# A change to a kernel

A Trainium2 kernel in Tile for eight cores. Each change is traced through the code before it is run; then its result is given, and at the end why.

## The inputs

From the reference program:

~~~python
D_MODEL = 1024
BATCH = 1
SEQ = 512
DEPTH = 1
N_META = 16
N_HEADS = 8
N_KV_HEADS = 2
HEAD_DIM = 128
Q_PER_KV = N_HEADS // N_KV_HEADS
ATTN_WIDTH = N_HEADS * HEAD_DIM
KV_WIDTH = N_KV_HEADS * HEAD_DIM
WINDOW = 128
BLOCK = 128
LRU_WIDTH = D_MODEL
LRU_BLOCKS = 8
LRU_BLOCK_DIM = LRU_WIDTH // LRU_BLOCKS
CONV_WIDTH = 4
LRU_C = 8.0
N_GROUPS = 4
EXPERTS_PER_GROUP = 4
N_EXPERTS = N_GROUPS * EXPERTS_PER_GROUP
TOP_K = 2
EXPERT_FF = 512
N_BRANCHES = 2
IN_WIDTH = ATTN_WIDTH + 2 * KV_WIDTH + 2 * LRU_WIDTH + N_BRANCHES * D_MODEL
IN_SPLITS = (ATTN_WIDTH, ATTN_WIDTH + KV_WIDTH, ATTN_WIDTH + 2 * KV_WIDTH,
             ATTN_WIDTH + 2 * KV_WIDTH + LRU_WIDTH, ATTN_WIDTH + 2 * KV_WIDTH + 2 * LRU_WIDTH)
EPS = 1e-6
NEG_INF = -1e30
kernel_name = 'hybrid_rglru_swa_hmoe_encoder_block'
~~~

The reference program's inputs, by name, type and shape, before any split over the cores:

~~~text
x: bfloat16 [1, 512, 1024]
meta_tokens: bfloat16 [16, 1024]
norm_mix_g: bfloat16 [1, 1024]
w_in: bfloat16 [1, 1024, 5632]
conv_w: bfloat16 [1, 4, 1024]
conv_b: bfloat16 [1, 1024]
lru_w_a: bfloat16 [1, 2, 8, 128, 128]
lru_b_a: bfloat16 [1, 2, 1024]
lru_w_x: bfloat16 [1, 2, 8, 128, 128]
lru_b_x: bfloat16 [1, 2, 1024]
lru_lambda: bfloat16 [1, 2, 1024]
attn_sink: bfloat16 [1, 8]
w_attn_branch: bfloat16 [1, 1024, 1024]
w_rec_branch: bfloat16 [1, 1024, 1024]
w_out: bfloat16 [1, 1024, 1024]
norm_ffn_g: bfloat16 [1, 1024]
w_group: bfloat16 [1, 1024, 4]
b_group: bfloat16 [1, 4]
w_router: bfloat16 [1, 1024, 16]
b_router: bfloat16 [1, 16]
moe_w_gate: bfloat16 [1, 16, 1024, 512]
moe_w_up: bfloat16 [1, 16, 1024, 512]
moe_w_down: bfloat16 [1, 16, 512, 1024]
final_norm_g: bfloat16 [1024]
~~~

## The kernel

This version passes the check below. Parts that the changes do not touch are left out, as marked.

~~~python
import numpy as np
from concourse import mybir
import concourse.bass as bass
from concourse.libnrt import PhysicalAddress
from concourse.replica_groups import get_dma_mask_from_physical, logical_to_physical_core_id
FP = mybir.dt.float32
BF = mybir.dt.bfloat16
AF = mybir.ActivationFunctionType
OP = mybir.AluOpType
AX = mybir.AxisListType
CORES = ("core_a", "core_b", "hbm")
NCORE = 8
D = 1024
KT = 8
T = 528
META = 16
REAL = 512
OWN = 64
EPS = 1e-6
NF = 12
def input_shard_spec():
    return {
        "conv_w": (None, None, CORES),
        "conv_b": (None, CORES),
        "lru_w_a": (None, None, CORES, None, None),
        "lru_w_x": (None, None, CORES, None, None),
        "lru_b_a": (None, None, CORES),
        "lru_b_x": (None, None, CORES),
        "lru_lambda": (None, None, CORES),
        "attn_sink": (None, CORES),
        "moe_w_gate": (None, CORES, None, None),
        "moe_w_up": (None, CORES, None, None),
        "moe_w_down": (None, CORES, None, None),
    }
def _const_table():
    p = np.arange(128)
    tri = (p[:, None] < p[None, :]).astype(np.float64)
    sel = (p[:, None] % 16 == np.arange(16)[None, :]).astype(np.float64)
    tab = np.concatenate([tri, sel], axis=1)
    import ml_dtypes
    return tab.astype(ml_dtypes.bfloat16)
def kernel(tc, ins, outs):
    nc = tc.nc
    out = outs[0]
    x, meta, w_in = ins["x"], ins["meta_tokens"], ins["w_in"]
    const_dram = nc.inline_tensor(_const_table(), name="consts")
    slope_dram = nc.inline_tensor(
        np.repeat(-np.exp2(-(np.arange(8, dtype=np.float32) + 1.0))[:, None], 128, axis=1).astype(np.float32),
        name="slopes")
    pid = nc.sync.partition_id()
    pid_v = nc.vector.partition_id()
    pid_p = nc.gpsimd.partition_id()
    with (
        tc.sbuf_pool(name="sb", bufs=1) as sb,
        tc.psum_pool(name="ps2", bufs=2) as ps2,
        tc.psum_pool(name="ps1", bufs=4) as ps1,
    ):
        def S(shape, dt, name, tag=None, bufs=None):
            if tag is None:
                return sb.tile(shape, dt, name=name)
            return sb.tile(shape, dt, name=name, tag=tag, bufs=bufs)
        def F(shape, dt, name):
            return S(shape, dt, name, tag="f", bufs=NF)
        def P1(shape, dt=FP):
            return ps1.tile(shape, dt, name="bank")
        def P2():
            return ps2.tile([128, 2, 512], FP, name="bank2")
        xb = S([128, 8, D], BF, "xb")
        dA, dB = xb[:, 0, :], xb[:, 1, :]
        dA = dA.rearrange("p (r c t) -> p r c t", r=8, c=2)
        dB = dB.rearrange("p (r c t) -> p r c t", r=8, c=2)
        dG = xb[:, 2:4, :].bitcast(FP).rearrange("p h (r c t) -> p (h r) c t", r=4, c=2)
        nall = xb[:, 4:8, :]
        gall = S([128, 4, 17], FP, "gall")
        wall = S([128, 4, 16], FP, "wall")
        cdk = S([128, 8, REAL], BF, "cdk")
        kvall = cdk[:]
        groups = [list(range(NCORE))]
        with tc.collective(
            replica_groups=groups, sems=13,
            shared_outs=[t[:] for t in (xb, gall, wall, cdk)],
        ) as cc:
            def send(dst, src, sem, **pattern):
                inc = cc.remote_dma_broadcast_einops(dst[:], src[:], remote_sem=sem, **pattern)
                cc.wait_inc(sem, inc, acquire=[dst[:]])
            TO_OWNER = "R (S b) a f -> S (R b) a f"
            def send_cols(dst, src, sem):
                send(dst.rearrange("p r c t -> p r (c t)"), src.rearrange("p r c t -> p r (c t)"), sem,
                     rearrange="R p S f -> S p R f")
            grp = pid // 4
            xall = S([128, 4, D], BF, "xall", "xx", 1)
            mt = S([META, D], BF, "meta", "f", NF)
            nc.scalar.dma_start(out=mt[:], in_=meta[:, :])
            vg = S([8, 128], BF, "vg")
            nc.scalar.dma_start(out=vg[:], in_=ins["norm_mix_g"][0, :].rearrange("(k p) -> k p", p=128))
            def xhalf(h):
                nc.sync.dma_start(out=xall[:, :, h * 512:(h + 1) * 512],
                                  in_=x[0, :, h * 512:(h + 1) * 512].rearrange("(i p) f -> p i f", p=128))
            xhalf(0)
            nslope = S([128, 1], FP, "nslope")
            nc.sync.dma_start(out=nslope[:], in_=slope_dram[bass.ds(pid, 1), :].rearrange("o p -> p o"))
            xhalf(1)
            xt = [xall[:, i, :] for i in range(4)]
            def wcols(name, col):
                t = S([128, KT, 128], BF, name, name, 1)
                nc.sync.dma_start(
                    out=t[:], in_=w_in[0, :, bass.ds(col, 128)].rearrange("(k p) n -> p k n", p=128))
                return t
            w_xr = wcols("w_xr", pid * 128 + 1536)
            mseg = S([128, 128], BF, "mseg")
            nc.sync.dma_start(out=mseg[:], in_=meta[:, :].rearrange("m (s f) -> (m s) f", f=128))
            w_k = wcols("w_k", grp * 128 + 1024)
            w_v = wcols("w_v", grp * 128 + 1280)
            lw = S([128, 4, 128], BF, "lw")
            for dr in range(2):
                nc.sync.dma_start(out=lw[:, 2 * dr, :], in_=ins["lru_w_a"][0, dr, 0, :, :])
                nc.sync.dma_start(out=lw[:, 2 * dr + 1, :], in_=ins["lru_w_x"][0, dr, 0, :, :])
            w_q = wcols("w_q", pid * 128)
            w_yr = wcols("w_yr", pid * 128 + 2560)
            w_g = S([128, KT, 2, 128], BF, "w_g")
            for c in range(2):
                nc.sync.dma_start(
                    out=w_g[:, :, c, :],
                    in_=w_in[0, :, bass.ds(pid * 128 + 3584 + 1024 * c, 128)].rearrange("(k p) n -> p k n", p=128))
            def wfull(name, src, after=None):
                t = S([128, KT, D], BF, name, "big", 3)
                if after is not None:
                    nc.vector.tensor_copy(t[0:1, 0, 0:1], after)
                nc.sync.dma_start(out=t[:], in_=src[0, :, :].rearrange("(k p) n -> p k n", p=128))
                return t
            vs = S([27, 128], BF, "vs")
            ct = S([128, 144], BF, "consts_sb")
            tri, sel = ct[:, 0:128], ct[:, 128:144]
            sinkb = S([128, 1], BF, "sinkb")
            wr = S([128, KT, 20], BF, "wr")
            bb = S([OWN, 20], BF, "bb")
            nc.sync.dma_start(out=ct[:], in_=const_dram[:, :])
            nc.sync.dma_start(out=wr[:, :, 0:4], in_=ins["w_group"][0, :, :].rearrange("(k p) n -> p k n", p=128))
            nc.sync.dma_start(out=wr[:, :, 4:20], in_=ins["w_router"][0, :, :].rearrange("(k p) n -> p k n", p=128))
            nc.sync.dma_start(out=bb[:, 0:4], in_=ins["b_group"][0:1, :].broadcast_to([OWN, 4]))
            nc.sync.dma_start(out=bb[:, 4:20], in_=ins["b_router"][0:1, :].broadcast_to([OWN, 16]))
            hres = S([OWN, D], BF, "hres")
            for a in range(4):
                nc.sync.dma_start(out=hres[16 * a:16 * a + 16, :], in_=x[0, bass.ds(pid * 16 + a * 128, 16), :])
            def wpart(t, src, ks, after=None):
                if after is not None:
                    nc.vector.tensor_copy(t[0:1, ks.start, 0:1], after)
                nc.sync.dma_start(out=t[:, ks, :], in_=src.rearrange("(k p) n -> p k n", p=128)[:, ks, :])
            Wr = S([128, KT, D], BF, "Wr", "big", 3)
            wpart(Wr, ins["w_rec_branch"][0, :, :], slice(0, 2))
            PE_, ACT_, DVE_, POOL_ = (mybir.EngineType.PE, mybir.EngineType.Activation, mybir.EngineType.DVE,
                                      mybir.EngineType.Pool)
            def warm(n, lhsT, rhs):
                pw = P1([128, 512])
                for _ in range(n):
                    nc.tensor.matmul(pw[:lhsT.shape[-1], :], lhsT, rhs, start=True, stop=True)
            def halves(ap):
                return ap.rearrange("p (j n) -> p j n", j=2)
            with tc.manual_schedule(engines={PE_, ACT_, DVE_, POOL_}):
                wide = S([128, 512], BF, "wide")
                nc.vector.memset(wide[:], 1.0)
                prime = S([128, 4], FP, "prime")
                nc.scalar.activation(prime[:, 0:1], wide[:, 0:1], AF.Square)
                identt = S([128, 128], BF, "ident")
                ident = identt[:]
                onesb = S([128, 128], BF, "onesb")
                nc.gpsimd.memset(onesb[:], 1.0)
                nc.gpsimd.affine_select(out=ident, in_=onesb[:], compare_op=OP.is_equal, fill=0.0,
                                        base=0, pattern=[[-1, 128]], channel_multiplier=1)
                ones = S([128, 128], FP, "ones")
                nc.gpsimd.memset(ones[:], 1.0)
                nhalf = S([128, 8], FP, "nhalf")
                nc.gpsimd.memset(nhalf[:], -0.5)
                epsb = S([128, 1], FP, "epsb")
                nc.gpsimd.memset(epsb[:], EPS)
                ss = S([128, 2, 8], FP, "ss")
                nc.gpsimd.memset(ss[:], 0.0)
                hot = S([10, 5, 128], BF, "hot")
                nc.gpsimd.memset(hot[:], 1.0)
                nc.gpsimd.affine_select(out=hot[:], in_=hot[:], compare_op=OP.is_ge, fill=0.0,
                                        base=0, pattern=[[-2, 5], [0, 128]], channel_multiplier=1)
                nc.gpsimd.affine_select(out=hot[:], in_=hot[:], compare_op=OP.is_ge, fill=0.0,
                                        base=1, pattern=[[2, 5], [0, 128]], channel_multiplier=-1)
                sel8 = S([128, META], FP, "sel8")
                nc.gpsimd.affine_select(out=sel8[:], in_=ones[:, 0:META], compare_op=OP.is_ge, fill=0.0,
                                        base=0, pattern=[[-8, META]], channel_multiplier=1)
                nc.gpsimd.affine_select(out=sel8[:], in_=sel8[:], compare_op=OP.is_ge, fill=0.0,
                                        base=7, pattern=[[8, META]], channel_multiplier=-1)
                idf = S([128, 128], FP, "idf")
                nc.gpsimd.tensor_copy(idf[:], ident)
                nc.gpsimd.dma_start(out=vs[0:4, :], in_=ins["conv_w"][0, :, :])
                nc.gpsimd.dma_start(out=vs[4:5, :], in_=ins["conv_b"][0:1, :])
                nc.gpsimd.dma_start(out=vs[5:7, :], in_=ins["lru_lambda"][0, :, :])
                nc.gpsimd.dma_start(out=vs[7:9, :], in_=ins["lru_b_a"][0, :, :])
                nc.gpsimd.dma_start(out=vs[9:11, :], in_=ins["lru_b_x"][0, :, :])
                nc.gpsimd.dma_start(out=vs[11:19, :], in_=ins["norm_ffn_g"][0, :].rearrange("(k p) -> k p", p=128))
                nc.gpsimd.dma_start(out=vs[19:27, :], in_=ins["final_norm_g"].rearrange("(k p) -> k p", p=128))
                nc.gpsimd.dma_start(out=sinkb[:], in_=ins["attn_sink"][0:1, 0:1].broadcast_to([128, 1]))
                xrp = S([128, T + 4], FP, "xrp")
                nc.gpsimd.memset(xrp[:, 0:2], 0.0)
                nc.gpsimd.memset(xrp[:, 2 + T:3 + T], 0.0)
                bi_i = F([128, 384], mybir.dt.int32, "bi_i")
                nc.gpsimd.iota(bi_i[:], pattern=[[-1, 384]], base=128, channel_multiplier=1)
                bias = S([128, 416], FP, "bias")
                nc.gpsimd.memset(bias[:, 0:16], 0.0)
                nc.gpsimd.memset(bias[:, 400:416], 0.0)
                bmid = bias[:, 16:400]
                nc.gpsimd.tensor_copy(bmid, bi_i[:])
                warm(6, wide[:, 0:128], wide[:])
                gT = S([128, KT], FP, "gT")
                pgv = P1([128, 128], BF)
                nc.tensor.transpose(pgv[:, 0:8], vg[:], ident[:8, :8])
                junk = F([128, D], BF, "junk")
                junk2 = F([128, D], BF, "junk2")
                msum = S([128, 1], FP, "msum")
                rinv = S([128, 8], FP, "rinv")
                sm = S([128, 27], FP, "sm")
                spt = S([128, 16], FP, "spt")
                g23 = sm[:, 11:27].rearrange("p (j k) -> p j k", j=2)
                lam = sm[:, 5:7]
                Rr = F([128, T], FP, "Rr")
                rinvT = S([10, 128], BF, "rinvT")
                rhl = S([128, 5, 2], BF, "rhl")
                nhl = S([128, 2, KT, T], BF, "nhl", "zz", 1)
                nh = [nhl[:, 0, k, :] for k in range(KT)]
                nl = [nhl[:, 1, k, :] for k in range(KT)]
                nown = S([128, 2, KT, 128 + META], BF, "nown", "nown", 1)
                j_p, j_v = pid_p % 4, pid_v % 4
                zx = P2()
                pr = P2()
                def half(i, h):
                    return xall[:, i, h * 512:(h + 1) * 512]
                def sq_act(i, h):
                    nc.scalar.activation(junk[:, 0:512], half(i, h), AF.Square, accum_out=ss[:, h, i:i + 1])
                def sq_dve(i, h):
                    nc.vector.scalar_tensor_tensor(junk2[:, 0:512], half(i, h), 1.0, half(i, h), op0=OP.mult, op1=OP.mult,
                                                   accum_out=ss[:, h, i:i + 1])
                pts = {}
                def trans(k):
                    pts[k] = P1([128, 512], BF)
                    for i in range(4):
                        nc.tensor.transpose(pts[k][:, i * 128:(i + 1) * 128], xt[i][:, k * 128:(k + 1) * 128], ident)
                def split(k):
                    split_h(k)
                    split_l(k)
                def split_h(k):
                    nc.scalar.activation(nh[k][:, META:T], pts[k][:], AF.Identity, scale=gT[:, k:k + 1])
                def split_l(k):
                    nc.vector.scalar_tensor_tensor(nl[k][:, META:T], pts[k][:], gT[:, k:k + 1], nh[k][:, META:T],
                                                   op0=OP.mult, op1=OP.subtract)
                def mm_x(k):
                    for src in (nh, nl):
                        for j in range(2):
                            nc.tensor.matmul(zx[:, j, 0:264], w_xr[:, k, :], src[k][:, j * 264:(j + 1) * 264],
                                             start=(k == 0 and src is nh), stop=(k == KT - 1 and src is nl))
                def own_copy(kk):
                    for c in range(2):
                        nc.gpsimd.tensor_copy(nown[:, c, kk, 0:128], nhl[:, c, kk, bass.ds(j_p * 128 + META, 128)])
                sq_dve(2, 0)
                nc.vector.tensor_copy(gT[:], pgv[:, 0:8])
                pmt = P1([128, KT, META], BF)
                for k in range(KT):
                    nc.tensor.transpose(pmt[:, k, :], mt[:, k * 128:(k + 1) * 128], ident[:META, :META])
                gm = S([128, KT, META], FP, "gm")
                nc.vector.tensor_tensor(gm[:], pmt[:], gT[:].rearrange("p (k o) -> p k o", o=1).broadcast_to([128, KT, META]),
                                        op=OP.mult)
                sq_act(0, 0)
                sq_dve(3, 0)
                trans(0)
                trans(1)
                trans(2)
                trans(3)
                split(0)
                split(1)
                nc.scalar.copy(nhl[:, 0, :, 0:META], gm[:])
                nc.vector.tensor_tensor(nhl[:, 1, :, 0:META], gm[:], nhl[:, 0, :, 0:META], op=OP.subtract)
                split(2)
                sq_act(1, 0)
                nc.scalar.activation(junk[:, 0:128], mseg[:], AF.Square, accum_out=msum[:])
                sq_dve(2, 1)
# ... lines 281 to 286 left out
                pms = P1([128, 128])
                nc.tensor.matmul(pms[:META, 0:1], sel8[:], msum[:], start=True, stop=True)
                nc.vector.tensor_copy(ss[:META, 0, 4:5], pms[:META, 0:1])
                nc.vector.tensor_scalar(rinv[:], ss[:, 0, :], 1.0 / D, EPS, op0=OP.mult, op1=OP.add)
# ... lines 291 to 316 left out
                for i in range(4):
                    nc.tensor.matmul(pr[:, 0, i * 128:(i + 1) * 128], hot[:, i, :], rinvT[:], start=True, stop=True)
                nc.tensor.matmul(pr[:, 1, 0:META], hot[:, 4, :], rinvT[:, 0:META], start=True, stop=True)
                nc.scalar.copy(Rr[:, META:T], pr[:, 0, :])
                nc.vector.tensor_copy(Rr[:, 0:META], pr[:, 1, 0:META])
# ... lines 322 to 337 left out
                for i in range(4):
                    st = S([128, 401], FP, f"st{i}", "st", 4)
                    W_ = (min(3, i + 1) - max(0, i - 1) + 1) * 128 + META
# ... lines 341 to 351 left out
                def kc(f):
                    for k in range(KT):
                        for c in range(2):
                            f(k, c, (k, c) == (0, 0), (k, c) == (KT - 1, 1))
# ... lines 356 to 362 left out
                def mm_q(ks):
                    for k in ks:
                        for src in (nh, nl):
                            nc.tensor.matmul(zq[:], w_q[:, k, :], src[k][:, META:T],
                                             start=(k == 0 and src is nh), stop=(k == KT - 1 and src is nl))
# ... lines 368 to 389 left out
                nc.vector.scalar_tensor_tensor(skv[:, 3, :], pv[:, 0:128], rj[:], skv[:, 2, :], op0=OP.mult, op1=OP.subtract)
                send(kvall.rearrange("p r (c n) -> p r c n", c=4), skv, cc.sems[7], repeat="R p c n -> S p R c n")
                wpart(Wr, ins["w_rec_branch"][0, :, :], slice(2, 4), skv[0:1, 3, 0:1])
                wpart(Wr, ins["w_rec_branch"][0, :, :], slice(4, 8), skv[0:1, 3, 0:1])
# ... lines 394 to 431 left out
                def mm_y(ks):
                    for k in ks:
                        for src in (nh, nl):
                            nc.tensor.matmul(zy[:], w_yr[:, k, :], src[k][:, META:T],
                                             start=(k == 0 and src is nh), stop=(k == KT - 1 and src is nl))
                mm_y(range(0, 6))
                pvm = ps2.tile([META, 2, 128], BF, name="bank2")
# ... lines 439 to 471 left out
                def by_owner(ap):
                    return ap.rearrange("p (a s b) -> p s a b", s=8, b=16)
                def owners(t, c, a0=0, a1=4):
                    return t[:, :, c, 16 * a0:16 * a1].rearrange("p s (a b) -> p s a b", b=16)
# ... lines 476 to 478 left out
                def scores(i):
# ... lines 480 to 492 left out
                    W_ = nk + META
# ... lines 494 to 502 left out
                def recip(i):
                    mx = pend[i][1]
                    nc.vector.reciprocal(mx[:, 3:4], mx[:, 2:3])
                def scale_p(i, st, mx, segs, b0, nb_):
                    W_ = nb_ * 128 + META
                    nc.scalar.activation(st[:, 0:W_], st[:, 0:W_], AF.Identity, scale=mx[:, 3:4])
                def probs(i, st, mx, segs, b0, nb_):
                    pT = P1([128, 4, 128])
                    Ph = S([128, 4, 128], BF, f"Ph{i}", "Ph", 2)
                    Pl = S([128, 4, 128], BF, f"Pl{i}", "Pl", 2)
                    for si, (so, sn) in enumerate(segs):
                        nc.tensor.transpose(pT[:sn, si, :], st[:, so:so + sn], idf[:])
                    nc.scalar.copy(Ph[:, 0:nb_, :], pT[:, 0:nb_, :])
                    nc.scalar.copy(Ph[:META, nb_, :], pT[:META, nb_, :])
                    nc.vector.tensor_tensor(Pl[:, 0:nb_, :], pT[:, 0:nb_, :], Ph[:, 0:nb_, :], op=OP.subtract)
                    nc.vector.tensor_tensor(Pl[:META, nb_, :], pT[:META, nb_, :], Ph[:META, nb_, :], op=OP.subtract)
                    return Ph, Pl
                def weigh(i, PP, st, mx, segs, b0, nb_):
                    if i % 2 == 0:
                        po_t[i // 2] = P1([128, 256])
                    po = po_t[i // 2][:, (i % 2) * 128:(i % 2) * 128 + 128]
                    nseg = len(segs)
                    full = [(n, si) for n in range(3) for si in range(nseg - 1)] + [(n, nseg - 1) for n in range(3)]
                    for n, si in full:
                        cp, cv = combos[n]
                        so, sn = segs[si]
                        vv = (vm[:, 0, :], vm[:, 1, :]) if si == nseg - 1 else (kv[:, b0 + si, 2, :], kv[:, b0 + si, 3, :])
                        nc.tensor.matmul(po, vv[cv], PP[cp][:sn, si, :], start=(n, si) == full[0], stop=(n, si) == full[-1])
                def attn_out(n):
                    src = by_owner(po_t[n][:])
                    h_, l_ = owners(sA, 0, 2 * n, 2 * n + 2), owners(sA, 1, 2 * n, 2 * n + 2)
                    nc.scalar.copy(h_, src)
                    nc.vector.tensor_tensor(l_, src, h_, op=OP.subtract)
                sG = S([128, 8, 2, 64], FP, "sG", "sg", 1)
                zg = []
                def gate(c, ks):
                    if not zg:
                        zg.append(P2())
                    for k in ks:
                        for src in (nh, nl):
                            nc.tensor.matmul(zg[0][:, c, :], w_g[:, k, c, :], src[k][:, META:T],
                                             start=(k == 0 and src is nh), stop=(k == KT - 1 and src is nl))
                zr = [F([128, REAL], FP, f"zr{c}") for c in range(2)]
                def gate_r(c):
                    nc.vector.tensor_tensor(zr[c][:], zg[0][:, c, :], Rr[:, META:T], op=OP.mult)
                def gate_act(c):
                    nc.scalar.activation(owners(sG, c), by_owner(zr[c][:]), AF.Tanh, scale=0.5)
# ... lines 550 to 564 left out
                def decay_in(dr, eng):
                    eng.tensor_tensor(tp_t[dr][:], tp_t[dr][:], ix_t[dr][:], op=OP.mult)
                def recur(dr):
                    a, u = a_t[dr], tp_t[dr]
                    h = F([128, T], FP, f"hd_scan{dr}")
                    if dr == 0:
                        nc.vector.tensor_tensor_scan(h[:], a[:], u[:], 0.0, op0=OP.mult, op1=OP.add)
                    else:
                        nc.vector.tensor_tensor_scan(h[:, ::-1], a[:, ::-1], u[:, ::-1], 0.0, op0=OP.mult, op1=OP.add)
                    hs.append(h)
# ... lines 575 to 605 left out
                nc.vector.tensor_tensor(owners(sB, 1), by_owner(rg[:]), owners(sB, 0), op=OP.subtract)
                send_cols(dB, sB[:], cc.sems[1])
                Wg = [S([128, KT, 512], BF, f"Wg{e}", tag, 1) for e, tag in ((0, "wg0"), (1, "xx"))]
                wpart(Wg[0], ins["moe_w_gate"][0, 0, :, :], slice(0, 4), sB[0:1, 7, 1, 0:1])
# ... lines 610 to 617 left out
                attn_out(1)
                send_cols(dA, sA[:], cc.sems[0])
                wpart(Wg[1], ins["moe_w_gate"][0, 1, :, :], slice(0, 4), sA[0:1, 7, 1, 63:64])
                gate_r(0)
# ... lines 622 to 624 left out
                nc.scalar.activation(prime[:, 2:3], sG[:, 0, 1, 0:1], AF.Sqrt, bias=epsb[:], scale=0.0)
                send_cols(dG, sG[:], cc.sems[2])
                wpart(Wg[1], ins["moe_w_gate"][0, 1, :, :], slice(4, 8), sG[0:1, 7, 1, 63:64])
            def moe(name, src, k, n, tag, bufs, after=None, eng=nc.vector):
                t = S([128, 2, k, n], BF, name, tag, bufs)
                for e in range(2):
                    if after is not None:
                        eng.tensor_copy(t[0:1, e, 0, 0:1], after)
                    nc.sync.dma_start(out=t[:, e, :, :], in_=src[0, e, :, :].rearrange("(k p) n -> p k n", p=128))
                return [t[:, 0, :, :], t[:, 1, :, :]]
            HV = (slice(0, 4), slice(4, 8))
            def mm64(pp, W, hl, ms, ks, fresh=True):
                for m in ms:
                    for k in ks:
                        for c in range(2):
                            nc.tensor.matmul(pp[m // 4][:, m % 4, :], W[:, k, m * 128:(m + 1) * 128], hl[:, k, c, :],
                                             start=fresh and m % 4 == 0 and k == 0 and c == 0,
                                             stop=m % 4 == 3 and k == KT - 1 and c == 1)
            def banks64():
                return [P1([128, 4, 64]), P1([128, 4, 64])]
            def gain(j, n=OWN):
                return g23[:, j, :].rearrange("p (k o) -> p k o", o=1).broadcast_to([128, KT, n])
            with tc.manual_schedule(engines={PE_, ACT_, DVE_, POOL_}):
# ... lines 648 to 658 left out
                for n, hv in enumerate(HV):
                    nc.tensor.matmul(pd[n], ident2[:], xTo[:, hv, :], start=True, stop=False)
                for n, hv in enumerate(HV):
                    nc.vector.scalar_tensor_tensor(m1[:, hv, :], dG[:, hv, 0, :], 1.0, pb[n][:], op0=OP.add, op1=OP.mult)
# ... lines 663 to 665 left out
                    if n == 0:
                        for m in range(8):
                            mm64(pd, Wo, mhl, (m,), range(0, 4), False)
                mm64(pd, Wo, mhl, range(0, 4), range(4, KT), False)
                mm64(pd, Wo, mhl, range(4, 8), range(4, KT), False)
                nc.gpsimd.memset(xb[0:OWN, 2:4, :], 0.0)
                u = F([128, 8, 64], FP, "un")
# ... lines 673 to 678 left out
                def hidden(n):
                    hv = HV[n]
                    nc.vector.tensor_tensor(u[:, hv, :], pd[n], ghalf[:, hv].rearrange(
                        "p (k o) -> p k o", o=1).broadcast_to([128, 4, OWN]), op=OP.mult)
                    nc.scalar.copy(uh[:, hv, :], u[:, hv, :])
                    nc.scalar.activation(sq2[:, hv, :], pd[n], AF.Square, scale=0.5)
                def sumsq(n):
                    for k in range(4 * n, 4 * n + 4):
                        nc.tensor.matmul(ppr[:OWN, 0:1], sq2[:, k, :], onesb[:, 0:1], start=k == 0, stop=k == KT - 1)
                def turn(n):
                    ptn = P1([128, 512], BF)
                    for k in range(4):
                        nc.tensor.transpose(ptn[:OWN, k * 128:(k + 1) * 128], uh[:, 4 * n + k, :], ident)
                    return ptn
                def logits(n):
                    for k in range(4 * n, 4 * n + 4):
                        for c in (uh, ul):
                            nc.tensor.matmul(plg[:OWN, 0:20], c[:, k, :], wr[:, k, :], start=k == 0 and c is uh,
                                             stop=k == KT - 1 and c is ul)
                def low(n):
                    nc.vector.tensor_tensor(ul[:, HV[n], :], u[:, HV[n], :], uh[:, HV[n], :], op=OP.subtract)
                incs = []
                def half(n):
                    ch = slice(n * 512, n * 512 + 512)
                    incs.append(cc.remote_dma_broadcast_einops(
                        nall[:, :, ch], nb[:, ch], remote_sem=cc.sems[3],
                        repeat="R (a b) f -> S (R b) a f", sizes=dict(a=4, b=16)))
                hidden(0)
                pt0 = turn(0)
# ... lines 708 to 722 left out
                half(1)
                cc.wait_inc(cc.sems[3], sum(incs), acquire=[nall])
                warm(8, uh[:, 7, :], Wg[1][:, 0, :])
                L_ = S([OWN, 20], FP, "L")
                nc.vector.scalar_tensor_tensor(L_[:], plg[:OWN, 0:20], r2, bb[:], op0=OP.mult, op1=OP.add)
                tk = S([OWN, 16], FP, "tk")
                BIG = 1e30
# ... lines 730 to 740 left out
                def low_of(n):
                    nc.vector.scalar_tensor_tensor(h1hl[:, 1, HV[n]], pd[n], 0.5, h1hl[:, 0, HV[n]],
                                                   op0=OP.mult, op1=OP.subtract)
# ... lines 744 to 747 left out
                top = S([OWN, 8], FP, "top")
                nc.vector.max(out=top[:], in_=E1f)
                nc.vector.tensor_scalar(sel1[:, 0:16], E1f, top[:, 1:2], 0.5, op0=OP.is_ge, op1=OP.mult)
                send(gall, sel1, cc.sems[4], repeat="R (a b) f -> S (R b) a f", sizes=dict(a=4, b=16))
                nc.vector.tensor_tensor(tk[:, 3:4], top[:, 0:1], top[:, 1:2], op=OP.subtract)
                nc.scalar.activation(tk[:, 4:5], tk[:, 3:4], AF.Tanh, scale=0.5)
                gA1 = S([OWN, 16], FP, "gA1")
                nc.vector.scalar_tensor_tensor(gA1[:], E1f, top[:, 0:1], sel1[:, 0:16], op0=OP.is_ge, op1=OP.subtract)
                low_of(0)
                low_of(1)
                warm(3, uh[:, 6, :], Wg[1][:, 0, :])
                pyT = {}
                TQ = (slice(0, 32), slice(32, 64))
                def base(q):
                    if q == 0:
                        pyT[q] = [P2(), P2()]
                        pyT["s"] = [pyT[q][0][:, 1, :], pyT[q][1][:, 1, :]]
                        pyT[q] = [t[:, 0, 0:128].rearrange("p (m c) -> p m c", m=4) for t in pyT[q]]
                    else:
                        pyT[q] = [P1([128, 4, 32])[:], P1([128, 4, 32])[:]]
                    for n, hv in enumerate(HV):
                        for c in range(2):
                            nc.tensor.matmul(pyT[q][n], ident, h1hl[:, c, hv, TQ[q]], start=c == 0, stop=False)
                msk = S([128, 4, 2], BF, "msk")
                nc.vector.tensor_scalar(msk[:], gall[:, :, bass.ds(pid_v * 2, 2)], 0.0, None, op0=OP.is_gt)
                far = S([128, 4, 2], FP, "far")
                nc.vector.tensor_scalar(far[:], gall[:, :, bass.ds(pid_v * 2, 2)], 0.0, 10000.0, op0=OP.is_le, op1=OP.mult)
                nc.vector.reciprocal(tk[:, 5:6], tk[:, 2:3])
                gts = S([OWN, 16], FP, "gts")
                nc.vector.scalar_tensor_tensor(gA1[:], gA1[:], tk[:, 4:5], sel1[:, 0:16], op0=OP.mult, op1=OP.add)
                nc.vector.tensor_scalar(gts[:], gA1[:], tk[:, 5:6], None, op0=OP.mult)
                send(wall, gts, cc.sems[12], repeat="R (a b) f -> S (R b) a f", sizes=dict(a=4, b=16))
                gh = S([128, 4, 2], FP, "gh")
                nc.gpsimd.tensor_scalar(gh[:], wall[:, :, bass.ds(pid_p * 2, 2)], 0.5, None, op0=OP.mult)
                ppos = P1([128, 4, 2])
                for a in range(4):
                    for b in range(a + 1):
                        nc.tensor.matmul(ppos[:, a, :], tri if b == a else onesb[:], msk[:, b, :], start=b == 0, stop=b == a)
                base(0)
                warm(1, uh[:, 5, :], Wg[1][:, 0, :])
                pos = S([128, 4, 2], FP, "pos")
                nc.vector.tensor_tensor(pos[:], far[:], ppos[:], op=OP.add)
                Wd = moe("Wd", ins["moe_w_down"], 4, D, "big", 3, pos[0:1, 0, 0:1], nc.gpsimd)
            cb = S([128, 4, D], BF, "cb", "big", 3)
            cmax = S([1, 1], mybir.dt.int32, "cmax")
            def count():
                mall = S([128, 4, 16], BF, "mall")
                nc.vector.tensor_scalar(mall[:], gall[:, :, 0:16], 0.0, None, op0=OP.is_gt)
                pcn = P1([128, 512])
                for a in range(4):
                    nc.tensor.matmul(pcn[0:1, 0:16], onesb[:, 0:1], mall[:, a, :], start=a == 0, stop=a == 3)
                nc.vector.tensor_reduce(cmax[:], pcn[0:1, 0:16], axis=AX.X, op=OP.max)
            def moe_pass(n):
                tg = f"_{n}"
                ps_ = pos
                if n:
                    ps_ = S([128, 4, 2], FP, "pos" + tg)
                    nc.vector.tensor_scalar(ps_[:], pos[:], -128.0 * n, None, op0=OP.add)
                Pm = F([128, 4, 2, 128], BF, "Pm" + tg)
                Pg = F([128, 4, 2, 128], BF, "Pg" + tg)
                for e in range(2):
                    for a in range(4):
                        nc.vector.tensor_scalar(Pm[:, a, e, :], iota[:], ps_[:, a, e:e + 1], gall[:, a, 16:17],
                                                op0=OP.is_equal, op1=OP.mult)
                for e in range(2):
                    for a in range(4):
                        nc.gpsimd.tensor_scalar(Pg[:, a, e, :], iota[:], ps_[:, a, e:e + 1], gh[:, a, e:e + 1],
                                                op0=OP.is_equal, op1=OP.mult)
                XT = S([128, 2, 8, 128], BF, "XT" + tg, "sg", 1)
                for e in range(2):
                    for j in range(2):
                        px = P1([128, 4, 128])
                        for a in range(4):
                            for jj in range(4):
                                dt_ = 4 * j + jj
                                nc.tensor.matmul(px[:, jj, :], nall[:, a, dt_ * 128:(dt_ + 1) * 128],
                                                 Pm[:, a, e, :], start=a == 0 and jj == 0, stop=a == 3 and jj == 3)
                        if j == 0:
                            nc.scalar.copy(XT[:, e, 0:4, :], px[:])
                        else:
                            nc.vector.tensor_copy(XT[:, e, 4:8, :], px[:])
                if n == 0:
                    count()
                hds = []
                for e in range(2):
                    pg, pu = P1([128, 4, 128]), P1([128, 4, 128])
                    for W, dst in ((Wg[e], pg), (Wu[e], pu)):
                        for m in range(4):
                            for k in range(KT):
                                nc.tensor.matmul(dst[:, m, :], W[:, k, m * 128:(m + 1) * 128],
                                                 XT[:, e, k, :], start=k == 0, stop=k == KT - 1)
                    hd = S([128, 4, 128], BF, f"hd{e}" + tg, f"hd{e}", 1)
                    th = F([128, 4, 128], FP, f"th{e}" + tg)
                    nc.scalar.activation(th[:], pg[:], AF.Tanh, scale=0.5)
                    nc.vector.scalar_tensor_tensor(th[:], th[:], 1.0, pg[:], op0=OP.add, op1=OP.mult)
                    nc.vector.tensor_tensor(hd[:], th[:], pu[:], op=OP.mult)
                    hds.append(hd)
                nc.scalar.activation(prime[:, 1:2], th[:, 0, 0:1], AF.Sqrt, bias=epsb[:], scale=0.0)
                if n == 0:
                    holder.append(nc.values_load(cmax[:], min_val=0, max_val=REAL))
                GT, Y = [], []
                for e in range(2):
                    ptg = P1([128, 4, 128], BF)
                    for a in range(4):
                        nc.tensor.transpose(ptg[:, a, :], Pg[:, a, e, :], ident)
                    gte = S([128, 4, 128], BF, f"GT{e}" + tg, f"GT{e}", 1)
                    nc.scalar.copy(gte[:], ptg[:])
                    GT.append(gte)
                for e in range(2):
                    ye = F([128, D], BF, f"Y{e}" + tg)
                    for h in range(2):
                        py = P1([128, 512])
                        for m in range(4):
                            nc.tensor.matmul(py[:], hds[e][:, m, :], Wd[e][:, m, h * 512:(h + 1) * 512],
                                             start=m == 0, stop=m == 3)
                        if h == 0:
                            nc.scalar.copy(ye[:, 0:512], py[:])
                        else:
                            nc.vector.tensor_copy(ye[:, 512:1024], py[:])
                    Y.append(ye)
                for a in range(4):
                    for h in range(2):
                        ch = slice(h * 512, h * 512 + 512)
                        pc = P1([128, 512])
                        for e in range(2):
                            nc.tensor.matmul(pc[:], GT[e][:, a, :], Y[e][:, ch], start=e == 0, stop=e == 1)
                        if n > 1:
                            nc.vector.tensor_tensor(cb[:, a, ch], cb[:, a, ch], pc[:], op=OP.add)
                        elif h == 1:
                            nc.scalar.copy(cb[:, a, ch], pc[:])
                        else:
                            nc.vector.tensor_copy(cb[:, a, ch], pc[:])
            of = [S([32, D], BF, f"of{q}", ("w_xr", "w_q")[q], 1) for q in range(2)]
            def exchange(dst, s):
                for q in range(2):
                    inc = 0
                    for a in (2 * q, 2 * q + 1):
                        inc += cc.remote_dma_broadcast_einops(dst[:, a:a + 1, :], cb[:, a:a + 1, :],
                                                              remote_sem=cc.sems[s + q], rearrange=TO_OWNER)
                    cc.wait_inc(cc.sems[s + q], inc, acquire=[dst[:, 2 * q:2 * q + 2, :]])
            def finish(parts, tg):
                v2 = S([128, 2, 8, 32], BF, "v2" + tg, "w_yr", 1)
                sq3 = F([128, 2, 8, 32], BF, "sq3" + tg)
                r3 = S([32, 2, 2], FP, "r3" + tg)
                pss, pf = {}, {}
                def total(q):
                    for m in range(8):
                        for a in range(2):
                            for n, cd in enumerate(parts):
                                nc.tensor.matmul(pyT[q][m // 4][:, m % 4, a * 16:(a + 1) * 16],
                                                 cd[:, 2 * q + a, m * 128:(m + 1) * 128], sel, start=False,
                                                 stop=m % 4 == 3 and a == 1 and n == len(parts) - 1)
                def squared(q, n):
                    nc.scalar.activation(sq3[:, q, HV[n]], pyT[q][n], AF.Square)
                def scaled(q, n):
                    nc.vector.tensor_tensor(v2[:, q, HV[n]], pyT[q][n], gain(1, 32)[:, HV[n], :], op=OP.mult)
                def rows(q):
                    pss[q] = pyT["s"][q]
                    for k in range(KT):
                        nc.tensor.matmul(pss[q][:32, 0:1], sq3[:, q, k, :], onesb[:, 0:1], start=k == 0, stop=k == KT - 1)
                    nc.scalar.activation(r3[:, q, 0:1], pss[q][:32, 0:1], AF.Sqrt, bias=epsb[:32, :], scale=1.0 / D)
                    nc.vector.reciprocal(r3[:, q, 1:2], r3[:, q, 0:1])
                def turned(q):
                    pf[q] = [P1([128, 384], BF), P1([128, 640], BF)]
                    for k in range(KT):
                        n, c = (0, k) if k < 3 else (1, k - 3)
                        nc.tensor.transpose(pf[q][n][:32, c * 128:(c + 1) * 128], v2[:, q, k, :], ident)
                def gather(q):
                    r = r3[:, q, 1:2]
                    nc.scalar.activation(of[q][:, 0:384], pf[q][0][:32, :], AF.Identity, scale=r)
                    nc.vector.tensor_scalar(of[q][:, 384:1024], pf[q][1][:32, :], r, None, op0=OP.mult)
                with tc.manual_schedule(engines={PE_, ACT_, DVE_, POOL_}):
                    total(0)
                    base(1)
                    for q in range(2):
                        if q:
                            total(q)
                        for n in range(2):
                            squared(q, n)
                            scaled(q, n)
                        rows(q)
                        turned(q)
                        gather(q)
            def to_root():
                for arm in tc.SwitchCoreId([POOL_]):
                    rank = arm.logical % NCORE
                    phys = [logical_to_physical_core_id(arm.logical - rank + r, arm.node_id_4) for r in range(NCORE)]
                    root = PhysicalAddress.from_phys(phys[0], node_id=arm.node_id_4)
                    masks = [get_dma_mask_from_physical(p, phys[0]) for p in phys]
                    for q in range(2):
                        part = xb[32 * q:32 * q + 32]
                        cc.remote_dma(part[:, rank, :], of[q][:], remote_sem=cc.sems[8 + q], pid=root.pnc,
                                      routing_id=root.rid, dma_engine_mask=masks[rank])
                    if rank == 0:
                        for q in range(2):
                            cc.wait_inc(cc.sems[8 + q], sum(m.bit_count() for m in masks), acquire=[xb[32 * q:32 * q + 32]])
            holder = []
            moe_pass(0)
            cd = cdk[:].rearrange("p (a c) n -> p a (c n)", c=2)
            exchange(cd, 5)
            with tc.If(holder[0] > 128, preferred_fallthrough_block=False, label="more") as more:
                for n in range(1, 4):
                    moe_pass(n)
                exchange(xb[:, 0:4, :], 10)
                finish([cd, xb[:, 0:4, :]], "_x")
                to_root()
            with more.Else():
                cc.rebase()
                finish([cd], "_0")
                to_root()
            for a in range(4):
                nc.sync.dma_start(
                    out=out[0, a * 128:(a + 1) * 128, :].rearrange("(s b) f -> b s f", s=8),
                    in_=xb[16 * a:16 * a + 16, :, :])
~~~

## The check

Each version is built for the chip and then run in the instruction-level simulator with its race detector on. The run must end, and the outputs must be finite and agree with the reference within bounds. A version can fail by a data race, a semaphore race, a deadlock, NaN or inf, wrong values, a read of memory that it has not written, or a refusal by the build. The simulator fills memory that was never written with NaN and refuses most reads of bytes that still belong to an earlier tile. Tile gives a tile its slot at its first write; tiles of one tag take their slots in the order in which the code first writes them, while other ready work may be reordered; a deadlock over slots is found when the kernel is built. The race detector takes semaphore waits and drains, with what follows from them, as order. Queue order serves between TensorE's matmuls and transposes, except in the row-tile case below; on another engine it does not order a compute instruction's write after an earlier compute instruction's read, whatever the distance. It also counts as data races, when nothing orders them, two engines on one PSUM bank and 32-partition quadrant, reads included; two matmuls from different row tiles of one tiling mode into one bank and quadrant; and two Pool instructions in which different Q7 cores both read or both write the same 16 partitions, the cores being counted from each operand's start partition. A wait on an engine's compute instruction covers its earlier compute instructions. Most reads of SBUF or PSUM bytes last written under another tensor's name are refused, padding included.

## Change 1, to the kernel above

~~~diff
--- before.py
+++ after.py
@@ -77,7 +77,7 @@
         kvall = cdk[:]
         groups = [list(range(NCORE))]
         with tc.collective(
-            replica_groups=groups, sems=13,
+            replica_groups=groups, sems=14,
             shared_outs=[t[:] for t in (xb, gall, wall, cdk)],
         ) as cc:
             def send(dst, src, sem, **pattern):
@@ -945,11 +945,15 @@
             moe_pass(0)
             cd = cdk[:].rearrange("p (a c) n -> p a (c n)", c=2)
             exchange(cd, 5)
-            with tc.If(holder[0] > 128, preferred_fallthrough_block=False, label="more") as more:
+            with tc.If(holder[0] > 0, preferred_fallthrough_block=False, label="more") as more:
                 for n in range(1, 4):
                     moe_pass(n)
                 exchange(xb[:, 0:4, :], 10)
                 finish([cd, xb[:, 0:4, :]], "_x")
+                nc.vector.tensor_copy(gts[:32, 0:1], of[1][:, 0:1])
+                inc = cc.remote_dma_broadcast_einops(wall[:], gts[:], remote_sem=cc.sems[13],
+                                                     repeat="R (a b) f -> S (R b) a f", sizes=dict(a=4, b=16))
+                cc.wait_inc(cc.sems[13], inc, acquire=[wall[:]], block_collective=True)
                 to_root()
             with more.Else():
                 cc.rebase()
~~~

### Trace

1. The diff, in order.
 - `sems=13` becomes `sems=14`, so index 13 becomes legal.
 - `holder[0] > 128` becomes `holder[0] > 0`, which selects the branch holding passes 1 to 3, `exchange(xb[:, 0:4, :], 10)` and the two-part `finish`.
 - A VectorE copy writes `gts[:32, 0:1]` (SBUF, FP) from `of[1][:, 0:1]` (BF).
 - A broadcast sends `gts` into every core's `wall` on semaphore 13.
 - A wait on 13 acquires `wall` with `block_collective=True`, before `to_root()`.

2. Semaphore indices. The printed uses are 0, 1, 2, 3, 4, 7 and 12. `exchange(cd, 5)` uses 5 and 6, `to_root` uses 8 and 9, and `exchange(..., 10)` uses 10 and 11. Index 13 is alone, and its single wait uses the `inc` returned by its single send. No other increment meets it.

3. Branch choice. `cmax` is the largest per-expert count of `gall > 0`. Every core holds the same `gall`, and each token has its top two marked, so the maximum is above 0. Every core takes the same arm, so no core waits on 10, 11 or 13 alone. The branch was already built in the passing version; its pool tags are unchanged, so the slot order gains nothing except the added copy, which uses existing tiles.

4. Do the extra passes spoil values? Pass 1 subtracts 128 from `pos`, pass 2 subtracts 256, pass 3 subtracts 384. A position below 128 becomes negative and matches no `iota` column; an unselected one stays near 10000 minus 384. If counts are at most 128, `Pm`, `XT`, `hd`, `Y` and `pc` are all zero. If some count is larger, its overflow is placed, 512 rows being covered. In pass 1, `n > 1` is false, so both halves of `cb` are freshly copied; passes 2 and 3 add. The total is pass 0 in `cd` plus the rest in `xb[:, 0:4, :]`. Pass 0 is not counted twice.

5. Can exchange 10 overwrite live `xb` bytes on a peer? Those columns held `dA`, `dB`, `dG`, consumed before hidden state and `nall` were sent. The Pool memset of `xb[0:OWN, 2:4, :]` precedes `gh` and `Pg` on Pool; the PE transposes of `Pg` wait on Pool, and that wait covers the memset. From there comes `cb`, then exchange 5, whose arrival the peer waits for ahead of the branch. The receiving total reads all 128 partitions, and the rearrangement 8 x 16 fills them.

6. PSUM in `finish`. Two P2 tiles hold four banks; `base(1)` holds two P1 banks and `turned(q)` two more, eight in total. The second part only adds more accumulating matmuls with `start=False`; `stop` moves to `n == 1`. `rows` starts its group in the other bank of each P2 tile, so its flag clearing, which the Trainium skill's PSUM page limits to one bank and its quadrants, spares the sums.

7. The hazard in this arm: a fast peer's `to_root` writes the root's `xb[0:64]` while the root's PE still reads `xb[:, 0:4, :]` as `lhsT`. In the else arm only `cdk` is read. Does the new exchange close this? On the root, `of[1]` follows `pf[1]`, `v2`, `pyT[1]` and `total(1)`, and PE runs `total(0)` earlier. The copy into `gts` reads `of[1]`, so the root's send on 13 comes after its last `xb` read. Peers need that increment to pass their wait, and `block_collective=True` stands between that wait and their `to_root` sends. The body of that option is not printed; its name and place fit the need.

8. Is the reuse of `wall` and `gts` safe? A peer's only printed read of `wall` is `gh` on Pool. That feeds `Pg`, `GT`, `cb` and then its exchange, which this core receives before `of[1]`. So the remote write follows every peer's read. The earlier send of `gts` fed those same peers' `wall`, so its read has ended before the copy. Later passes use `gh`, never `wall`.

9. Legality. The copy is SBUF to SBUF on 32 partitions from partition 0, a BF to FP cast. Rows 32 to 63 and other columns of `gts` were written by `tensor_scalar`. `of[1]` column 0 comes from ScalarE in `gather(1)`. The broadcast repeats the form, shapes and dtype of the earlier `wall` send.

10. Root's remaining bytes: `xb[:, 4:8, :]` was `nall`, last read in pass 3, before exchange 10. Exchange writes from all peers are awaited by the root before its totals, hence before any `to_root`.

11. Forecast: a pass. The riskiest access is the remote write into the root's `xb` during `total`; the wait on `cc.sems[13]` with `block_collective=True` closes it. The remaining doubt is that option and the first-time execution of the branch.

Verdict before the run: it passes the check (chance of passing: 77 in 100).

### Result

The version passed the check.

## Why change 1 passed

A near version failed with a data race:

~~~text
concourse.bass_interp.WorkerRaceCondition: Worker process crashed during simulation: 1 (exit code 1)
Worker 1 raised bass_rust.RaceCondition: Multi-core race on xb_109: prior op issued by core 0, current op issued by core 2 (detected on core 0)
WRITE(xb_109) without proper synchronization with prior op READ(xb_109) which is core 0 PE instruction #3454, but this WRITE is only synchronized with core 0 PE instructions through #3333.
Prior Instruction I-7261 :  PE Ldweights wait:S[DMAHOSTGEN0_88]>=80 in=[dt.bfloat16@xb_109_set+2048:[[8192, 128], [1, 128]]] tile_size=(128, 128) tile_position=(0, 0)  layer=timed_kernel
[cut]
~~~

From that version to this one:

~~~diff
--- before.py
+++ after.py
@@ -78,5 +78,5 @@
         groups = [list(range(NCORE))]
         with tc.collective(
-            replica_groups=groups, sems=13,
+            replica_groups=groups, sems=14,
             shared_outs=[t[:] for t in (xb, gall, wall, cdk)],
         ) as cc:
@@ -951,4 +951,8 @@
                 exchange(xb[:, 0:4, :], 10)
                 finish([cd, xb[:, 0:4, :]], "_x")
+                nc.vector.tensor_copy(gts[:32, 0:1], of[1][:, 0:1])
+                inc = cc.remote_dma_broadcast_einops(wall[:], gts[:], remote_sem=cc.sems[13],
+                                                     repeat="R (a b) f -> S (R b) a f", sizes=dict(a=4, b=16))
+                cc.wait_inc(cc.sems[13], inc, acquire=[wall[:]], block_collective=True)
                 to_root()
             with more.Else():
~~~

The riskiest place is the root's `xb`. `finish([cd, xb[:, 0:4, :]], "_x")` reads it on PE, and in `to_root()` each core writes the root's `part[:, rank, :]`, a slice of the same tensor. The semaphores of `exchange` say that data arrived at a receiver; they do not say that the root finished reading it.

The near version shows the gap. Core 2's write met core 0's Ldweights at `xb_109_set+2048`. With 8192 elements per partition, that is slot 2, column 0: the operand of `total(1)` at a = 0, m = 0, and also the slot that rank 2 writes. The printed message stops before the write instruction, but `total(1)` reads slot 2 only after the full count of `exchange(xb[:, 0:4, :], 10)`, so the write of core 2 that remains is its `to_root` send, and the added lines stand directly ahead of that send.

The added lines close it. `tensor_copy(gts[:32, 0:1], of[1][:, 0:1])` depends on `gather(1)` and so on PE work issued after `total(1)`; the check says that a wait on an engine's compute instruction covers its earlier compute instructions. The broadcast of `gts` therefore leaves the root after its last `xb` read. The full count on `cc.sems[13]` needs every sender, the root included.

The deciding rule is a settled fact of the tools: by default `wait_inc` holds no engine, while `block_collective=True` is a Pool wait that holds later sends. `to_root` touches no `wall`, so `acquire=[wall[:]]` alone would not hold it (not run).

On a chip. No chip run of this version is shown, and a pass in the simulator leaves that open.

The trace in hindsight. The forecast was right. Step 7 decided it: it named the root's late `xb` reads and the order from `total(1)` through `of[1]`, `gts` and semaphore 13 to the peers' sends. One clause of step 5 is false: the peer does not wait for the arrival of exchange 5 "ahead of the branch". `exchange` calls `cc.wait_inc` without `block_collective=True`, so that call executes nothing; later accesses of `cd` wait for the count, and the first printed ones are in `total`, after the sends of `exchange(xb[:, 0:4, :], 10)`. Step 5 therefore does not show what keeps those sends behind the peer's memset.

Step 7 left `block_collective=True` as a guess ("fit the need"); the settled rule confirms the Pool wait, and the pass agrees with it. Step 5's claim that `dA`, `dB` and `dG` were consumed earlier rests partly on left-out lines, and the run reported no race there. The doubt about the newly forced branch is settled for this run. No second fault was named.

To carry over. When cores push results into a buffer that the receiver still reads as an earlier exchange's destination, check for a signal sent after the receiver's last read and for a wait that really holds the sends; here `block_collective=True` is needed because the sends do not touch the acquired buffer.
